# A change to a kernel

A Trainium2 kernel in raw Bass. Each change is traced through the code before it is run; then its result is given, and at the end why.

## The inputs

From the reference program:

~~~python
D_MODEL = 1024
BATCH = 1
SEQ = 256
DEPTH = 1
DEC_BATCH = 8
DEC_SEQ = 8
PAST_LEN = 1024
PAGE_SIZE = 128
HEAD_DIM = 64
N_HEADS = D_MODEL // HEAD_DIM
A_HEADS = N_HEADS // 2
B_HEADS = N_HEADS - A_HEADS
B_KV_HEADS = 2
B_GROUP = B_HEADS // B_KV_HEADS
A_PATTERNS = ((128, 1), (512, 4), (2048, 16))
A_BUF_MAX = 2048
CMP_LEN = 32
CMP_STRIDE = 16
CMP_HID = 256
SEL_BLOCK = 64
SEL_TOPN = 16
WIN = 512
BAND_BLOCK = 128
SEL_QBLOCK = 16
ROPE_THETA = 500000.0
ROT_DIM = HEAD_DIM // 4
ATTN_SCALE = HEAD_DIM ** -0.5
PEER_HEADS = 8
PEER_KEYS = 128
PEER_EXPERTS = PEER_KEYS * PEER_KEYS
PEER_DK = 256
PEER_TOPK = 16
PEER_CHUNK = 256
LN_EPS = 1e-5
DN_ALPHA = (2 * DEPTH) ** 0.25
DN_BETA = (8 * DEPTH) ** -0.25
PROJ_SIZES = (A_HEADS * HEAD_DIM,) * 3 + (B_HEADS * HEAD_DIM,) + (B_KV_HEADS * HEAD_DIM,) * 6 + (3 * B_HEADS,)
PROJ_DIM = sum(PROJ_SIZES)
kernel_name = 'hymba_longnet_nsa_peer'
~~~

The reference program's inputs, by name, type and shape:

~~~text
x_prompt: float32 [1, 256, 1024]
x_sample: float32 [8, 8, 1024]
cache_a_k: float32 [1, 8, 1024, 8, 64]
cache_a_v: float32 [1, 8, 1024, 8, 64]
cache_cmp_k: float32 [1, 80, 128, 2, 64]
cache_cmp_v: float32 [1, 80, 128, 2, 64]
cache_sel_k: float32 [1, 80, 128, 2, 64]
cache_sel_v: float32 [1, 80, 128, 2, 64]
cache_win_k: float32 [1, 8, 512, 2, 64]
cache_win_v: float32 [1, 8, 512, 2, 64]
page_table: int32 [8, 8]
w_in: float32 [1, 1024, 2840]
w_o: float32 [1, 1024, 1024]
cmp_pe_k: float32 [1, 32, 64]
cmp_w1_k: float32 [1, 2048, 256]
cmp_w2_k: float32 [1, 256, 64]
cmp_pe_v: float32 [1, 32, 64]
cmp_w1_v: float32 [1, 2048, 256]
cmp_w2_v: float32 [1, 256, 64]
ln1_g: float32 [1, 1024]
ln1_b: float32 [1, 1024]
ln2_g: float32 [1, 1024]
ln2_b: float32 [1, 1024]
peer_wq: float32 [1, 1024, 2048]
peer_k1: float32 [1, 8, 128, 128]
peer_k2: float32 [1, 8, 128, 128]
peer_u: float32 [1, 16384, 1024]
peer_v: float32 [1, 16384, 1024]
~~~

## The kernel

This version passes the check below. Parts that the changes do not touch are left out, as marked.

~~~python
from contextlib import ExitStack
import numpy as np
import concourse.bass as bass
from concourse import mybir
F32 = mybir.dt.float32
F32R = mybir.dt.float32r
BF16 = mybir.dt.bfloat16
I32 = mybir.dt.int32
U32 = mybir.dt.uint32
ALU = mybir.AluOpType
ACT = mybir.ActivationFunctionType
AX = mybir.AxisListType
class Names:
    pass
P = 128
D = 1024
KD = D // P
SEQ = 256
NB = 8
NT = 8
ROWS = SEQ + NB * NT
TILES = 3
RT = [P, P, NB * NT]
PAST = 1024
HD = 64
HEADS = 8
# ... lines 27 to 39 left out
WOFF = [KD * c for c in np.cumsum([0] + WCOLS).tolist()]
# ... lines 41 to 43 left out
NC_S = 63
# ... lines 45 to 48 left out
C0_W = P + 2 * TILES * HALF
# ... lines 50 to 54 left out
def project_block(nc, d, t, s):
    with ExitStack() as ctx:
        sb = lambda n, sh, dt=F32: ctx.enter_context(nc.sbuf_tensor(n, sh, dt))
        xT = t.big[:, 0:KD * ROWS].rearrange("p (k n) -> p k n", k=KD)
        xh, xl = sb("x_hi", [P, KD, HWC], F32R), sb("x_lo", [P, KD, SEQ], F32R)
# ... lines 60 to 63 left out
        hr = [hr2[:, 0], hr2[:, 1], t.OT[:].rearrange("p k n -> p (k n)")[:, 0:HR_W]]
        idle = sb("idle_columns", [P, 512], BF16)
        rt = t.big[:, BIG_RT:BIG_W2].rearrange("p (x g n) -> p x g n", x=4, g=ROPED)
        ps = [t.psum[:, i] for i in range(6)]
# ... lines 68 to 81 left out
        def _(sp):
# ... lines 83 to 86 left out
                if u >= 3:
                    sp.wait_ge(s["w_lo"], u - 2)
                sp.dma_start(w[u % 3][:, 0:c], d.w_in[:, WOFF[n] + x * c:WOFF[n] + (x + 1) * c]).then_inc(s[f"w_in{u % 3}"], 16)
                if (n, x) == (1, 0):
                    sp.dma_start(c0[:], d.c0).then_inc(s["c0"], 16)
                    sp.dma_start(t.pe, d.pe).then_inc(s["c0"], 16)
                    sp.dma_start(t.ptab[:], d.page_table).then_inc(s["ptab"], 16)
                if (n, x) == (2, 0):
                    sp.dma_start(t.w1k, d.w1k).then_inc(s["w1"], 16)
                if (n, x) == (3, 0):
                    sp.dma_start(t.w1v, d.w1v).then_inc(s["w1"], 16)
            sp.wait_ge(s["evac"], 3 * (nblk - 1))
            for i in range(TILES):
                sp.dma_start(d.o_kv[P * i:P * i + RT[i], :], hk[0:RT[i], i, 512:1024]).then_inc(s["out_kv"], 16)
            for i in range(TILES):
                r, o = RT[i], P * i
                sp.wait_ge(s["roped"], i + 1)
                sp.dma_start(d.o_ak[o:o + r, :], hr[i][0:r, HR_KA:HR_KS]).then_inc(s["out0"], 16)
                sp.dma_start(d.o_ksw[o:o + r, :], hr[i][0:r, HR_KS:HR_W]).then_inc(s["out0"], 16)
            sp.wait_ge(s["evac"], 3 * nblk)
            for i in range(TILES):
                sp.dma_start(d.o_av[P * i:P * i + RT[i], :], hk[0:RT[i], i, 0:512]).then_inc(s["out0"], 16)
            sp.wait_ge(s["out_kv"], 48)
            sp.wait_ge(s["out0"], 16 * 9)
        @block.tensor
        def _(pe):
            def turn(i):
                pe.wait_ge(s["c0"], 32)
                pe.wait_ge(s["roped"], i + 1)
# ... lines 116 to 121 stand in the diff
                                          ident[0:RT[i], 0:RT[i]])
                    mm.then_inc(s["turned"], 1)
            def turn_prompt(a):
                for i in range(2):
                    mm = pe.transpose(rows_turned[a][:, P * i:P * i + P], hk[:, i, HK_KC + P * a:HK_KC + P * a + P], ident)
                mm.then_inc(s["cmp_turn"], 1)
            pe.wait_ge(s["cmp_rp"], 1)
            for x in range(16):
                pe.matmul(t.psum[:, 7], idle[:, 0:P], idle[:], start=True, stop=True)
            for u, (n, x) in enumerate(steps):
                pe.wait_ge(s["w_lo"], u + 1)
                c = WCOLS[n]
                for i in range(TILES):
                    if n >= 2 and x == 0:
                        pe.wait_ge(s["evac"], 3 * (n - 2) + i + 1)
                    out = ps[3 * (n % 2) + i]
                    for k in range(2):
                        for y, (a, b) in enumerate(((xh, wh), (xh, wl), (xl, wh))[0:3 if i < 2 else 2]):
                            mm = pe.matmul(out[:, 0:c], a[:, 2 * x + k, P * i:P * i + P], b[:, u % 2, k * c:(k + 1) * c],
                                           start=(x + k + y == 0), stop=(x == 3 and k == 1 and y == (2 if i < 2 else 1)))
                    if x == 3 and i < 2:
                        mm.then_inc(s["proj"], 1)
                mm.then_inc(s["w_used"], 1)
            pe.wait_ge(s["c0"], 32)
            pe.wait_ge(s["evac"], 3 * (nblk - 1))
            for a in range(2):
                turn_prompt(a)
            for i in range(TILES):
                turn(i)
        @block.scalar
        def _(act):
            def evac(n):
                if n:
                    act.wait_ge(s["evac"], 3 * n)
                for i in range(TILES):
# ... lines 157 to 160 left out
                    if i == 2:
                        c = WCOLS[n]
                        act.activation(low[:, 0:c], ps[3 * (n % 2) + 2][64:P, 0:c], ACT.Copy).then_inc(s["h_low"], 1)
                        continue
                    src = ps[3 * (n % 2) + i]
                    for dst, a, b in places(n, i):
                        ins = act.activation(dst, src[:, a:b], ACT.Copy)
                    ins.then_inc(s["evac"], 1)
            for u, (n, x) in enumerate(steps):
                c = 2 * WCOLS[n]
                if n == 0:
                    k = slice(2 * x, 2 * x + 2)
                    act.wait_ge(s[f"x_in{x}"], 16)
                    act.activation(xh[:, k, 0:ROWS], xT[:, k], ACT.Copy)
# ... lines 175 to 177 left out
                act.activation(wh[:, u % 2, 0:c], w[u % 3][:, 0:c], ACT.Copy).then_inc(s["w_hi"], 1)
# ... lines 179 to 188 left out
            def own_pages(a):
                act.wait_ge(s["cmp_turn"], a + 1)
                for k in range(KVH):
                    for x in range(2):
                        src = rows_turned[a][k * HD:(k + 1) * HD].rearrange("p (w g r x) -> p x w r g", w=2, g=8, x=2)[:, x]
                        ins = act.activation(t.cpg[x * HD:(x + 1) * HD, 0, PAGES:PAGES + 2, a, k], src, ACT.Copy)
                ins.then_inc(s["cmp_rp"], 1)
            for i in range(TILES):
                for g in range(5):
                    u, n = 5 * i + g, 4 if g < 4 else 2
                    if u % 2:
                        act.wait_ge(s["turned"], u + 1)
                        act.activation(TT[:, 4 * g:4 * g + n, P * i:P * i + RT[i]], pt[u % 2][:, 0:n, 0:RT[i]], ACT.Copy).then_inc(s["turned_act"], 1)
# ... lines 202 to 204 left out
        def _(ve):
            cos = lambda i: c0[:, P + HALF * i:P + HALF * (i + 1)]
            sin = lambda i: c0[:, P + HALF * (TILES + i):P + HALF * (TILES + i + 1)]
# ... lines 208 to 218 left out
            def turned_out(i, parts):
                for g in parts:
                    u, n = 5 * i + g, 4 if g < 4 else 2
                    if u % 2:
                        continue
                    ve.wait_ge(s["turned"], u + 1)
                    ve.tensor_copy(TT[:, 4 * g:4 * g + n, P * i:P * i + RT[i]], pt[u % 2][:, 0:n, 0:RT[i]]).then_inc(s["turned_out"], 1)
            def evac_last(n):
                ve.wait_ge(s["h_low"], n + 1)
                ve.wait_ge(s["evac"], 3 * n + 2)
                for dst, a, b in places(n, 2):
                    ins = ve.scalar_tensor_tensor(dst, ps[3 * (n % 2) + 2][0:64, a:b], 1.0, low[:, a:b], ALU.mult, ALU.add)
# ... lines 231 to 267 left out
        def _(gp):
            gp.memset(idle[:], 0.0)
# ... lines 270 to 317 left out
def compress_block(nc, d, t, s):
    with ExitStack() as ctx:
# ... lines 320 to 328 left out
        pc = sb("smp_cmp", [64, NB, NC_S])
# ... lines 330 to 335 left out
        bank = lambda i: t.psum[:, i]
        ph = [bank(h)[:, 0:2 * (NG_ALL + 1)].rearrange("p (k n) -> p k n", k=KVH) for h in range(2)]
        po = bank(2)
        block = ctx.enter_context(nc.Block())
        pages, w1, w2 = t.cpg, [t.w1k, t.w1v], [t.w2k, t.w2v]
        hk, TT, OT, ident, ca = t.hk, t.TT, t.OT, t.c0[:, 0:P], t.ca
        units = [(b, a) for b in range(NB - 2) for a in range(2)] + [(b, a) for a in range(2) for b in (NB - 2, NB - 1)]
        blocks = lambda b: NC_S if b else NC_ALL
        NK = len(units) - 2
# ... lines 345 to 353 left out
        def _(sp):
# ... lines 355 to 382 left out
            sp.wait_ge(s["cmp_hid"], 2 * len(units))
            sp.dma_start(t.va[:, 1].rearrange("p j n -> p (j n)"), d.a_v[1]).then_inc(s["ld_v1"], 16)
        @block.gpsimd
        def _(gp):
# ... lines 387 to 402 left out
            for u in range(len(units)):
                if u:
                    gp.wait_ge(s["cmp_hid"], 2 * u)
                for x in range(4):
                    keep_copy(gp, d, s, 16 + 4 * u + x)
                for h in range(2):
                    for v in prompt_steps(u, h):
                        for x in range(4, 3 * NU // 4):
                            if last_reader(x - 4) == v:
                                q_diag(x)
        @block.tensor
        def _(pe):
            pe.wait_ge(s["w1"], 32)
            def hidden(u, h, part=range(CMP_W1)):
                b, a = units[u]
                if h == 0:
                    pe.wait_ge(s[f"cmp_pg{b % 2}"], 16 * PAGES * (b // 2 + 1))
                if u and part[0] == 0:
                    pe.wait_ge(s["cmp_gelu"], 2 * (u - 1) + h + 1)
                pages_n = PAGES if b else PAGES + 3
                n = 8 * pages_n
                for c in part:
                    rhs = pages[:, b % 2, 0:pages_n, a, :, c % 8, :].rearrange("p g k b -> p k g b")
                    o = ph[h][:, :, 1:1 + n] if c < 8 else ph[h][:, :, 0:n]
                    mm = pe.matmul(o.rearrange("p k (g b) -> p k g b", b=8), w1[a][:, c, h * P:(h + 1) * P], rhs,
                                   start=(c == 0), stop=(c == CMP_W1 - 1), skip_group_check=True)
                if part[-1] == CMP_W1 - 1:
                    mm.then_inc(s["cmp_hid"], 1)
            def second(u):
                b, a = units[u]
                n = blocks(b)
                if u == 0:
# ... lines 435 to 447 stand in the diff
                                               start=(h == 0), stop=(h == 1))
                mm.then_inc(s["cmp_second"], 1)
            def p_scores(u):
                i, c, k = PUNITS[u]
                n = prompt_shape(u)[0]
                if u >= 2:
                    pe.wait_ge(s["p_masked"], u - 1)
                pe.wait_ge(s["p_q"], prompt_queries(u) + 1)
                keys = {"A": TT[:, KA0 + c, 0:n], "cmp": t.kc[:, NB, 0:min(n, NC_P)], "sel": TT[:, KS0, 0:n], "win": TT[:, KW0, 0:n]}[k]
                for e in range(2):
                    mm = pe.matmul(bank(3 + u % 2)[:, 256 * e:256 * e + n], qd[:, prompt_queries(u) % 4, e, :], keys, start=True, stop=True)
                mm.then_inc(s["p_scores"], 1)
            def p_turn(u):
                n, nk, kr = prompt_shape(u)
                pe.wait_ge(s["p_weighed"], u + 1)
                if u >= 2:
                    pe.wait_ge(s["p_turned_out"], u - 1)
                for e in range(2):
                    for x in range(nk):
                        mm = pe.transpose(bank(5 + u % 2)[0:kr, (2 * e + x) * P:(2 * e + x + 1) * P], pp[:, u % 4, e, x * P:x * P + kr], ident)
                mm.then_inc(s["p_turned"], 1)
            def p_pv(u):
                i, c, k = PUNITS[u]
                n, nk, kr = prompt_shape(u)
                pe.wait_ge(s["p_turned_out"], u + 1)
                g = u // 4
                if k == "cmp" or g and k == "A":
                    pe.wait_ge(s["p_OT"], 2 * g + (k == "cmp"))
                for x in range(nk):
                    for e in range(2):
                        v = {"A": hk[:, x, (2 * c + e) * HD:(2 * c + e + 1) * HD], "cmp": t.vc[0:min(kr, NC_P), NB, e * HD:(e + 1) * HD],
# ... lines 479 to 483 left out
            def prompt(u, h):
                for v in prompt_steps(u, h):
                    if v == 0:
                        pe.wait_ge(s["cmp_done"], 1)
                    if v == 4:
                        pe.wait_ge(s["cmp_done"], 2)
# ... lines 490 to 495 left out
            def block_scores():
                pe.wait_ge(s["diag"], 12)
                pe.wait_ge(s["cmp_done"], NK)
                pe.wait_ge(s["p_OT"], NU // 2)
                for b in range(NB):
                    mm = pe.matmul(bank(3)[0:64, b * NC_S:(b + 1) * NC_S], qn[:, 0, b, :], t.kc[:, b, :], start=True, stop=True)
                mm.then_inc(s["i_mm"], 1)
            def block_turn():
                pe.wait_ge(s["i_pc"], 4)
                for b in range(NB):
                    mm = pe.transpose(bank(5)[0:NC_S, b * 64:(b + 1) * 64], pc[:, b, :], ident[0:64, 0:64])
                mm.then_inc(s["i_mm"], 1)
            def block_sums():
                pe.wait_ge(s["i_pc"], 5)
                for b in range(NB):
                    mm = pe.matmul(bank(4)[0:64, b * NSEL:(b + 1) * NSEL], pcT[:, b, :], ca[0:NC_S, CA_OV:CA_OV + NSEL], start=True, stop=True)
# ... lines 512 to 515 left out
            for u in range(len(units)):
# ... lines 517 to 535 left out
            second(len(units) - 1)
        @block.scalar
        def _(act):
# ... lines 539 to 545 left out
            def p_out(u):
# ... lines 547 to 552 left out
                act.activation(dst, src, ACT.Copy).then_inc(s["p_turned_out"], 1)
            def p_OT(u):
                i, c, k = PUNITS[u]
                act.wait_ge(s["p_pv"], u + 1)
                act.activation(OT[:, c + (0 if k == "A" else 4), P * i:P * i + P], bank(7)[:, 0:P], ACT.Copy).then_inc(s["p_OT"], 1)
            def gelu(u, h):
                b, a = units[u]
                n = blocks(b)
                act.wait_ge(s["cmp_hid"], 2 * u + h + 1)
                if b == 0:
                    act.wait_ge(s["cmp_bias"], 2 * a + h + 1)
                if u >= 2:
                    act.wait_ge(s["cmp_second"], u - 1)
                act.activation(hid[:, u % 2, h, :, 0:n], ph[h][:, :, 1:1 + n], ACT.Gelu_apprx_tanh,
                               bias=bias[:, a, h:h + 1]).then_inc(s["cmp_gelu"], 1)
            def prompt(u, h):
                for v in prompt_steps(u, h):
                    if 3 <= v < NU + 3:
                        p_out(v - 3)
                    if v >= 4 and PUNITS[v - 4][2] in ("A", "win"):
                        p_OT(v - 4)
                    if v < NU:
                        p_exp(v)
            for u in range(len(units)):
                gelu(u, 0)
                if u == NK + 1:
                    act.wait_ge(s["i_mm"], 2)
                    act.activation(pcT.rearrange("p b r -> p (b r)"), bank(5)[0:NC_S, :], ACT.Copy).then_inc(s["i_pc"], 1)
                prompt(u, 0)
                if u == NK:
                    act.wait_ge(s["i_pc"], 2)
                    act.activation(pc[:], pc[:], ACT.Exp).then_inc(s["i_pc"], 1)
                gelu(u, 1)
# ... lines 586 to 592 stand in the diff
                ve.wait_ge(s["diag_zero"], 4)
                for c in range(4):
                    for e in range(2):
                        h = slice(e * HD, (e + 1) * HD)
                        n = e * NT
                        ve.tensor_copy(qa[h, :, c, n:n + NT], TT[h, QA0 + c, SEQ:ROWS].rearrange("p (b t) -> p b t", t=NT)).then_inc(s["diag"], 1)
                for x, q0 in enumerate((QB0, QR0)):
                    for e in range(2):
                        h = slice(e * HD, (e + 1) * HD)
                        ve.tensor_copy(qn[h, x, :, e * 32:(e + 1) * 32].rearrange("p b (g t) -> p b g t", t=NT),
                                       TT[h, q0:q0 + G, SEQ:ROWS].rearrange("p g (b t) -> p b g t", t=NT)).then_inc(s["diag"], 1)
            def p_mask(u):
                i, c, k = PUNITS[u]
                n = prompt_shape(u)[0]
                ve.wait_ge(s["p_scores"], u + 1)
                if u >= 4:
                    ve.wait_ge(s["p_turned"], u - 3)
                base, w = {"A": (CA_PA, P), "cmp": (CA_PB, NC_P)}.get(k, (CA_PC, P))
                mask = ca[:, base + w * i:base + w * i + n].unsqueeze(1).broadcast_to([P, 2, n])
                v = pp[:, u % 4, :, 0:n]
                ve.scalar_tensor_tensor(v, bank(3 + u % 2).rearrange("p (e n) -> p e n", e=2)[:, :, 0:n], SCALE, mask, ALU.mult, ALU.add)\
                  .then_inc(s["p_masked"], 1)
                ve.wait_ge(s["p_masked"], u + 1)
                z = nm[:, 2 * u:2 * u + 2]
                if k != "cmp":
                    ve.tensor_reduce(z, v, AX.X, ALU.max, negate=True).then_inc(s["p_max"], 1)
                else:
                    j = (u // 4) + 1
                    ve.tensor_reduce(z, v, AX.X, ALU.max, negate=True).then_inc(s["p_cmax"], 1)
                    ve.wait_ge(s["p_cmax"], j)
# ... lines 623 to 644 left out
            def compressed(u):
                b, a = units[u]
                ve.wait_ge(s["cmp_second"], u + 1)
                if a == 0:
                    if b == 0:
                        ve.tensor_copy(t.kc[:, NB, 0:NC_P], po[:, 64:NC_ALL])
                    ve.tensor_copy(t.kc[:, b, :], po[:, 0:NC_S]).then_inc(s["cmp_done"], 1)
                else:
                    if b == 0:
                        ve.tensor_copy(t.vc[0:NC_P, NB, :], po[0:NC_P, P:2 * P])
                    ve.tensor_copy(t.vc[:, b, :], po[0:NC_S, 0:P]).then_inc(s["cmp_done"], 1)
# ... lines 656 to 669 left out
            over = lambda z: z.unsqueeze(2).broadcast_to([64, NB, NC_S])
            def block_weights():
                ve.wait_ge(s["i_mm"], 1)
                ve.tensor_scalar(pc[:].rearrange("p b n -> p (b n)"), bank(3)[0:64, 0:NB * NC_S], SCALE, None, ALU.mult).then_inc(s["i_dve"], 1)
# ... lines 674 to 705 left out
            for u in range(len(units)):
# ... lines 707 to 724 left out
def attention_block(nc, d, t, s, front):
    with ExitStack() as ctx:
# ... lines 727 to 745 left out
        hk, TT, OT, ident = t.hk, t.TT, t.OT, t.c0[:, 0:P]
        ca, gs = t.ca, t.gs
        bank = lambda i: t.psum[:, i]
        chunk = lambda b, n: 6 * b + n
        @block.sync
        def _(sp):
            wo = t.big[:].rearrange("p (k n) -> p k n", k=KD)
            def keys(b):
                if b < NB:
                    sp.wait_ge(s["s_scores"], chunk(b - 2, 3) + 1)
                    sp.dma_start(ka[:, b % 2], d.a_k[b]).then_inc(s[f"ld_ka{b % 2}"], 16)
                    sp.dma_start(kw[:, b % 2], d.w_k[b]).then_inc(s[f"ld_ka{b % 2}"], 16)
                else:
                    x = b - NB
                    sp.wait_ge(s["s_scores"], chunk(b - 2, 3) + 1)
                    for k in range(4 * x, 4 * x + 4, 2):
                        sp.dma_start(wo[:, k:k + 2], d.w_o[:, k:k + 2]).then_inc(s[f"ld_wo{x}"], 16)
# ... lines 763 to 786 left out
        def _(pe):
            def chunk_begin(b, n):
                q = chunk(b, n)
                if q >= 3:
                    pe.wait_ge(s["s_read"], q - 2)
# ... lines 792 to 831 left out
                    pe.transpose(o[0:NT, 320:384], z[:, SW + 512:SW + NKW], id64)
                    mm = pe.transpose(o[0:NT, 384:512], a[:, PAST:NKA], ident)
                mm.then_inc(s["s_turned"], 1)
            def values(b):
                q = b % 2
                pe.wait_ge(s["s_turned_out"], 4 * b + 4)
                pe.wait_ge(s[f"ld_v{q}"], 64 * (b // 2 + 1))
                if b >= 2:
                    pe.wait_ge(s["s_normed"], b - 1)
                o = bank(5 + q)
                sel, win, cmp = o[0:64, 2 * P:3 * P], o[64:P, 3 * P:4 * P], o[64:P, P:2 * P]
                for j in range(8):
                    mm = pe.matmul(sel, zB[:, q, j, :], t.pages[b % 3][:, j, 1, :], start=(j == 0), stop=False)
                    if j == 7:
                        mm.then_inc(s["s_sel_used"], 1)
                    if j < 4:
                        pe.matmul(win, zB[:, q, 8 + j, :], vw[:, q, j, :], start=(j == 0), stop=False)
                    if j == 4:
                        pe.matmul(win, zB[0:NT, q, 13, :], vn[:, q, 640:768], start=False, stop=True)
                    if j == 5:
                        pe.matmul(cmp, pcT[:, b, :], t.vc[:, b, :], start=True, stop=True)
                pe.matmul(sel, zB[0:NT, q, 12, :], vn[:, q, 512:640], start=False, stop=True)
                for j in range(9):
                    for c in range(4):
                        w, v = (zA[:, q, j, :], va[:, q, j, :]) if j < 8 else (zAn[:, q, :], vn[:, q, 0:512])
                        mm = pe.matmul(o[c * PR:(c + 1) * PR, 0:P], w[:, c * PR:(c + 1) * PR], v[:, c * P:(c + 1) * P], start=(j == 0), stop=(j == 8))
                mm.then_inc(s["s_pv"], 1)
            def turn_out(b):
                pe.wait_ge(s["s_normed"], b + 1)
                if b:
# ... lines 862 to 879 stand in the diff
                if b < NB:
# ... lines 881 to 886 stand in the diff
        def _(act):
            def s_exp(b, n):
                act.wait_ge(s["s_max"], 3 * b + n + 1)
                if n == 0:
                    v, z = sA[:, b % 2, :], stA[:, b, :]
                elif n == 1:
                    v, z = sB[:, b % 2, SW:SW + NKW], stB[:, b, 1, :]
                else:
                    v, z = sB[:, b % 2, SS:SS + NKA], stB[:, b, 0, :]
                act.activation(v, v, ACT.Exp, bias=z[:, 0:1], accum_out=z[:, 1:2]).then_inc(s["s_exp"], 1)
            def s_out(b, n):
                w, q = 4 * b + n, b % 2
                act.wait_ge(s["s_turned"], w + 1)
                if n == 0 and b >= 2:
                    act.wait_ge(s["s_pv"], b - 1)
                o = bank(3 + w % 2)
                if n < 2:
                    ins = act.activation(zA[:, q, 4 * n:4 * n + 4, :].rearrange("p j r -> p (j r)"), o, ACT.Copy)
                elif n == 2:
                    ins = act.activation(zB[:, q, 0:8, :].rearrange("p j r -> p (j r)"), o, ACT.Copy)
                else:
                    act.activation(zB[:, q, 8:12, :].rearrange("p j r -> p (j r)"), o[:, 0:256], ACT.Copy)
                    act.activation(zB[0:NT, q, 12:14, :].rearrange("p j r -> p (j r)"), o[0:NT, 256:384], ACT.Copy)
                    ins = act.activation(zAn[:, q, :], o[0:NT, 384:512], ACT.Copy)
                ins.then_inc(s["s_turned_out"], 1)
            def s_OT(b):
                act.wait_ge(s["s_out_turned"], b + 1)
                r = slice(SEQ + NT * b, SEQ + NT * (b + 1))
                o = bank(7)
                for e in range(2):
                    h = slice(e * HD, (e + 1) * HD)
                    act.activation(OT[h, 0:4, r], o[h, 0:P].rearrange("p (c q) -> p c q", c=4)[:, :, e * NT:(e + 1) * NT], ACT.Copy)
                    ins = act.activation(OT[h, 4:8, r], o[h, P:P + 64].rearrange("p (k g q) -> p k g q", k=KVH, g=G)[:, e], ACT.Copy)
# ... lines 920 to 930 left out
        def _(ve):
            read = lambda ins: ins.then_inc(s["s_read"], 1)
            def masked(b, n, dst, bk0, w, mask):
                r = dst.shape[0]
                return ve.scalar_tensor_tensor(dst, bank(chunk(b, n) % 3)[0:r, bk0:bk0 + w], SCALE, mask, ALU.mult, ALU.add)
            def negmax(b, n):
                ve.wait_ge(s["s_read"], chunk(b, [2, 3, 5][n]) + 1)
# ... lines 938 to 958 left out
            for b in range(NB):
                a, z = sA[:, b % 2, :], sB[:, b % 2, :]
                ve.wait_ge(s["s_scores"], chunk(b, 0) + 1)
# ... lines 962 to 966 left out
                for x in range(2):
                    ve.wait_ge(s["s_scores"], chunk(b, 1 + x) + 1)
# ... lines 969 to 971 left out
                ve.wait_ge(s["s_scores"], chunk(b, 3) + 1)
# ... lines 973 to 976 left out
                for x in range(2):
                    ve.wait_ge(s["s_scores"], chunk(b, 4 + x) + 1)
                    m = pen[:, b, 8 * x:8 * x + 8].unsqueeze(2).broadcast_to([64, 8, 64])
                    read(ve.scalar_tensor_tensor(z[:, SS + 512 * x:SS + 512 * (x + 1)].rearrange("p (j n) -> p j n", n=64),
                                                 bank(chunk(b, 4 + x) % 3)[64 * x:64 * x + 64].rearrange("p (j n) -> p j n", n=64), SCALE, m, ALU.mult, ALU.add))
# ... lines 982 to 995 left out
        self.s, self.first, self.order, self.x, self.psum, self.y, self.lnp, self.bn, self.mv = s, first, order, x, psum, y, lnp, bn, mv
    def turn(self, i):
        return self.first + self.order.index(i)
    def moments(self, ve, i, halves=None):
# ... lines 1000 to 1057 left out
def early_hidden(pe, t, s, n, u):
    if n >= 2:
        pe.wait_ge(s["hp_out"], n - 1)
    for k in range(KD):
        mm = pe.matmul(t.psum[:, 5 + 2 * (n % 2), 0:SEQ], u[:, k * P:(k + 1) * P], t.xT[:, k, 0:SEQ], start=(k == 0), stop=(k == KD - 1))
    mm.then_inc(s["hp_mm"], 1)
def early_out(act, d, t, s, n):
# ... lines 1065 to 1068 left out
    act.activation(t.hp[:, m], t.psum[:, 5 + 2 * m, 0:SEQ], ACT.Copy).then_inc(s["hp_out"], 1)
# ... lines 1070 to 1072 left out
def route_block(nc, d, t, s):
    with ExitStack() as ctx:
        sb = lambda n, sh, dt=F32: ctx.enter_context(nc.sbuf_tensor(n, sh, dt))
        wo = t.big[:].rearrange("p (k n) -> p k n", k=KD)
        xr = sb("x_rows", [P, TILES, D])
        ln = sb("ln1", [P, 2, D])
        wq = sb("wq_ring", [P, 4, KD, P])
# ... lines 1080 to 1097 left out
        ids = sb("expert_ids", [P, HU, TOPK])
        den = sb("gate_sum", [P, 2, HU])
        cT = sb("ids_turned", [P, SEQ])
        gT = sb("gates_turned", [P, SEQ])
        ii = sb("ids_int", [P, 2, SEQ], I32)
        ui = sb("row_ids_int", [P, 64], I32)
        bn = sb("ln1_bn", [P, 12])
        mv = sb("ln1_mv", [P, TILES, 4])
        io = sb("iota_pairs", [P, NPAIR])
        block = ctx.enter_context(nc.Block())
        OT, x1, ident = t.OT, t.x1, t.c0[:, 0:P]
        bank = lambda i: t.psum[:, i]
        def out_rows(i, h):
            r0 = 64 * h if i == 2 else 0
            return bank(2 * i + h)[r0:r0 + RT[i], :]
        norm = Norm(s, 0, [0, 1, 2], lambda i: xr[0:RT[i], i, :], out_rows, lambda i: x1[0:RT[i], i, :], ln, bn, mv)
        by_group = [[(0, 0), (1, 0)], [(0, 1), (1, 1)], [(0, 2), (1, 2), (2, 0)], [(0, 3), (1, 3), (2, 1)]]
        units = [x for g in by_group for x in g]
        head = lambda u: 8 * units[u][0] + 2 * units[u][1]
        after_unit = {4: 0, 5: 1, 6: 2}
        @block.sync
        def _(sp):
            for i in range(TILES):
                sp.dma_start(xr[0:RT[i], i, :], d.x_rows[P * i:P * i + RT[i], :]).then_inc(s["ld_xr"], 16)
            sp.dma_start(ln[:, 0, :], d.ln1_g.partition_broadcast(P)).then_inc(s["ld_xr"], 16)
            sp.dma_start(ln[:, 1, :], d.ln1_b.partition_broadcast(P)).then_inc(s["ld_xr"], 16)
            sp.dma_start(io[:], d.iota_pairs).then_inc(s["ld_ky"], 16)
            sp.dma_start(ky[:], d.peer_keys).then_inc(s["ld_ky"], 16)
            for j in range(HH):
                if j >= 4:
                    sp.wait_ge(s["q_mm"], j - 3)
                if j == 8:
                    sp.wait_ge(s["o_mm"], TILES)
                    for n in range(4):
                        load_early(sp, d, t, s, n)
                sp.dma_start(wq[:, j % 4], d.peer_wq[j]).then_inc(s[f"ld_wq{j % 4}"], 16)
            sp.wait_ge(s["ln_l"], TILES)
            sp.wait_ge(s["ln_r"], TILES)
            sp.dma_start(t.x1[64:P, 2, :], t.x1[0:64, 2, :]).then_inc(s["x1_twice"], 16)
            sp.dma_start(t.big[:, BIG_IOTA:BIG_IOTA + P], d.iota).then_inc(s["iota_in"], 16)
            sp.dma_start(t.big[:, 4 * D:5 * D], d.ln2_g.partition_broadcast(P)).then_inc(s["ld_ln2"], 16)
            sp.dma_start(t.big[:, 5 * D:6 * D], d.ln2_b.partition_broadcast(P)).then_inc(s["ld_ln2"], 16)
            for n in range(4, EARLY_R + 3):
                sp.wait_ge(s["hp_mm"], n - 3)
                load_early(sp, d, t, s, n)
        @block.tensor
        def _(pe):
            def early(n):
                pe.wait_ge(s[f"ld_p{n % 4}"], 16 * (n // 4 + 1))
                early_hidden(pe, t, s, n, t.big[:, n % 4 * D:(n % 4 + 1) * D])
# ... lines 1148 to 1155 stand in the diff
                for x in range(2 * i, 2 * i + 2):
                    pe.wait_ge(s["ln_r" if x % 2 else "ln_l"], i + 1)
                    if x >= 2:
                        pe.wait_ge(s["x_out"], x - 1)
                    for y in range(4):
                        k = 4 * (x % 2) + y
                        mm = pe.transpose(bank(6 + x % 2)[:, y * P:y * P + RT[i]], x1[0:RT[i], i, k * P:(k + 1) * P], ident[0:RT[i], 0:RT[i]])
                    mm.then_inc(s["x_turn"], 1)
            def queries(j, c):
# ... lines 1165 to 1171 stand in the diff
            turn(1)
            pe.wait_ge(s["x_out"], 4)
            for j in range(2):
                pe.wait_ge(s[f"ld_wq{j}"], 16)
                queries(j, slice(0, SEQ))
            turn(2)
            pe.wait_ge(s["x_out"], 6)
            for j in range(2):
                queries(j, slice(SEQ, ROWS)).then_inc(s["q_mm"], 1)
            pe.wait_ge(s["ld_ky"], 32)
            for g in range(4):
                for j in range(max(2, 4 * g), 4 * g + 4):
                    pe.wait_ge(s[f"ld_wq{j % 4}"], 16 * (j // 4 + 1))
                    pe.wait_ge(s["q_out"], j - 1)
                    queries(j, slice(0, ROWS)).then_inc(s["q_mm"], 1)
                pe.wait_ge(s["q_out"], 4 * g + 4)
                for i, l in by_group[g]:
                    u = units.index((i, l))
                    if u >= 2:
                        pe.wait_ge(s["sc_out"], u - 1)
                    for j in range(4):
                        for r0, q in ([(0, 4 * l + j)] if i < 2 else [(0, 4 * l + j), (64, 4 * l + 8 + j)]):
                            mm = pe.matmul(bank(2 + u % 2)[r0:r0 + RT[i], j * P:(j + 1) * P], qT[:, q, P * i:P * i + RT[i]], ky[:, q, :],
                                           start=True, stop=True)
                    mm.then_inc(s["sc_mm"], 1)
                    if u in after_unit:
                        early(after_unit[u])
            for n in range(len(after_unit), EARLY_T):
                early(n)
            pe.wait_ge(s["q_out"], HH)
            pe.wait_ge(s["x_out"], 6)
            pe.wait_ge(s["id_sum"], len(units))
# ... lines 1204 to 1212 left out
        def _(act):
            for i in range(TILES):
                norm.root(act, i)
                norm.scale(act, i)
                for x in range(2 * i, 2 * i + 2):
                    c = 4 * (x % 2)
                    act.wait_ge(s["x_turn"], x + 1)
                    act.activation(xT[:, c:c + 4, P * i:P * i + RT[i]], bank(6 + x % 2).rearrange("p (c q) -> p c q", q=P)[:, :, 0:RT[i]],
                                   ACT.Copy).then_inc(s["x_out"], 1)
            act.wait_ge(s["x_out"], 6)
            for g in range(4):
                for j in range(4 * g, 4 * g + 4):
                    act.wait_ge(s["q_mm"], j + 1)
                    act.activation(qT[:, j, :], bank(j % 2)[:, 0:ROWS], ACT.Copy).then_inc(s["q_out"], 1)
                for x in by_group[g]:
                    u = units.index(x)
# ... lines 1229 to 1231 left out
                    act.activation(sc[:, u % 3], bank(2 + u % 2).rearrange("p (j n) -> p j n", n=P), ACT.Copy).then_inc(s["sc_out"], 1)
                    if u in after_unit:
                        early_out(act, d, t, s, after_unit[u])
                if g == 0:
                    act.activation(t.x1h[:], xT[:, :, 0:SEQ], ACT.Copy).then_inc(s["x_hi"], 1)
# ... lines 1237 to 1243 left out
        def _(gp):
            gp.wait_ge(s["ld_xr"], 80)
            for i in range(TILES):
                norm.right(gp, i)
            gp.wait_ge(s["ln_r"], TILES)
            for u in range(len(units)):
# ... lines 1250 to 1256 left out
                    gp.tensor_tensor(cv[:, :, o:o + n], y[:, :, 1, 0:n], y[:, :, 0, a].unsqueeze(2).broadcast_to([P, 2, n]), ALU.add)
                gp.tensor_tensor(cv[:, :, POFF[8]:NPAIR], y[:, :, 0, 8:16], y[:, :, 1, 0].unsqueeze(2).broadcast_to([P, 2, 8]), ALU.add)\
                  .then_inc(s["pair_v"], 1)
                z = ixf[:, q].rearrange("p (h e) k -> p h e k", e=2)
                gp.wait_ge(s["ixf"], u + 1)
                if u >= 2:
                    gp.wait_ge(s["id_mul"], u - 1)
                gp.tensor_scalar(i128[:, q], z[:, :, 0, :], float(P), None, ALU.mult).then_inc(s["pr128"], 1)
                gp.wait_ge(s["pr128"], u + 1)
                for a in range(8):
                    n, o = PAIRS[a], POFF[a]
                    gp.tensor_tensor(ci[:, q, :, o:o + n], z[:, :, 1, 0:n], i128[:, q, :, a].unsqueeze(2).broadcast_to([P, 2, n]), ALU.add)
                gp.tensor_tensor(ci[:, q, :, POFF[8]:NPAIR], i128[:, q, :, 8:16], z[:, :, 1, 0].unsqueeze(2).broadcast_to([P, 2, 8]), ALU.add)\
                  .then_inc(s["pair"], 1)
                gp.wait_ge(s["pair"], u + 1)
                gp.wait_ge(s["id_eq"], u + 1)
                if u >= 2:
                    gp.wait_ge(s["id_sum"], u - 1)
                gp.tensor_tensor(pi[:, q].rearrange("p h k n -> p h n k"), eq[:, q], ci[:, q].unsqueeze(3).broadcast_to([P, 2, NPAIR, TOPK]), ALU.mult).then_inc(s["id_mul"], 1)
                if u < 8:
                    for x in range(2):
                        keep_copy(gp, d, s, 2 * u + x)
                if u == 0:
                    gp.wait_ge(s["x_hi"], 1)
                    gp.tensor_tensor(t.x1l[:], xT[:, :, 0:SEQ], t.x1h[:].bitcast(F32), ALU.subtract).then_inc(s["x_lo"], 1)
        @block.vector
        def _(ve):
            ve.wait_ge(s["ld_ky"], 32)
            ve.tensor_copy(iop[:], io[:].unsqueeze(2).broadcast_to([P, NPAIR, TOPK])).then_inc(s["g_den"], 1)
            ve.wait_ge(s["g_den"], 1)
            ve.wait_ge(s["ld_xr"], 80)
            for i in range(TILES):
                r = RT[i]
                ve.wait_ge(s["o_mm"], i + 1)
                norm.moments(ve, i)
                norm.centre(ve, i)
                norm.factors(ve, i)
                norm.left(ve, i)
            def top16(n, base, src, src2, vals, idxs, names):
                a, b, c = names
                for j in range(n):
                    ve.max(vals(j)[:, 0:8], src(j)).then_inc(s[a], 1)
                ve.wait_ge(s[a], base + n)
                for j in range(n):
                    ve.max_index(idxs(j)[:, 0:8], vals(j)[:, 0:8], src(j))
                    ve.match_replace(src2(j), vals(j)[:, 0:8], src(j), LOW).then_inc(s[b], 1)
                ve.wait_ge(s[b], base + n)
                for j in range(n):
                    ve.max(vals(j)[:, 8:16], src2(j)).then_inc(s[a + "b"], 1)
                ve.wait_ge(s[a + "b"], base + n)
                for j in range(n):
                    ve.max_index(idxs(j)[:, 8:16], vals(j)[:, 8:16], src2(j)).then_inc(s[c], 1)
            def ids_of(u):
                ve.wait_ge(s["id_mul"], u + 1)
                ve.tensor_reduce(ids[:, head(u):head(u) + 2], pi[:, u % 2], AX.X, ALU.add).then_inc(s["id_sum"], 1)
            for u in range(len(units)):
                q = u % 2
                ve.wait_ge(s["sc_out"], u + 1)
                if u >= 2:
                    ve.wait_ge(s["pair_v"], u - 1)
                    ve.wait_ge(s["pair"], u - 1)
                top16(4, 4 * u, lambda j: sc[:, u % 3, j], lambda j: sc2[:, j], lambda j: v[:, q, j], lambda j: ix[:, q, j],
                      ("top", "topr", "top2"))
                ve.wait_ge(s["top2"], 4 * (u + 1))
                ve.tensor_copy(ixf[:, q], ix[:, q]).then_inc(s["ixf"], 1)
                if u:
                    ids_of(u - 1)
# ... lines 1324 to 1344 left out
            ids_of(len(units) - 1)
# ... lines 1346 to 1350 left out
            ve.wait_ge(s["id_sum"], len(units))
# ... lines 1352 to 1371 left out
HWC = TILES * P
# ... lines 1373 to 1378 left out
def expert_block(nc, d, t, s):
    with ExitStack() as ctx:
# ... lines 1381 to 1394 left out
        E = t.OT[:].rearrange("p k n -> p (k n)")[:, 0:2 * GT * NE].rearrange("p (s r j) -> p s r j", s=2, r=GT)
# ... lines 1396 to 1401 left out
        half_sums = t.OT[:].rearrange("p k n -> p (k n)")
        acc, low = half_sums[:, 0:D], half_sums[0:64, D:2 * D]
        bn = sb("ln2_bn", [P, 12])
        mv = sb("ln2_mv", [P, TILES, 4])
        block = ctx.enter_context(nc.Block())
        bank = lambda i: t.psum[:, i]
# ... lines 1408 to 1411 left out
        norm = Norm(s, TILES, [2, 0, 1], x1, sums, x1, ln, bn, mv)
# ... lines 1413 to 1420 left out
        def _(sp):
# ... lines 1422 to 1468 left out
            for i in norm.order:
                for h, done in enumerate(("ln_l", "ln_r")):
                    c = (slice(0, LEFT[TILES + i]), slice(LEFT[TILES + i], D))[h]
# ... lines 1472 to 1475 left out
        def _(pe):
            pe.sem_inc(s["c_mm"], 2)
            pe.sem_inc(s["y_mm"], 1)
            def product1(n, q):
                pe.wait_ge(s["u_lo"], n + 1)
                pe.wait_ge(s["gelu"], n)
                for k in range(KD):
# ... lines 1483 to 1485 left out
                    mm = pe.matmul(H[:, 0:SEQ], ul[:, q, kc], x1h[:, k, :], start=False, stop=(k == KD - 1))
# ... lines 1487 to 1516 left out
            for g in range(GROUPS):
# ... lines 1518 to 1521 left out
                if g == 1:
                    pe.wait_ge(s["u_lo"], 1)
                    for k in range(KD):
# ... lines 1525 to 1527 left out
                        mm = pe.matmul(H[:, 0:SEQ], ul[:, 0, kc], x1h[:, k, :], start=False, stop=(k == KD - 1))
# ... lines 1529 to 1545 left out
        def _(act):
# ... lines 1547 to 1549 left out
            def u_hi(q, w):
                act.wait_ge(s[f"ld_u{q}"], w)
                act.activation(uh[:, q], us[:, q], ACT.Copy).then_inc(s["u_hi"], 1)
            def v_hi(p, q):
                act.wait_ge(s[f"ld_v2{q}"], (p - q) * 8 + 16)
                act.wait_ge(s["y_mm"], p + 1)
                act.activation(vh[:, q], vs[:, q], ACT.Copy).then_inc(s["v_hi"], 1)
            def W_out(c, g, r, q):
                act.wait_ge(s["c_mm"], c + 3)
                act.activation(W[:, g % 2, :, bass.ds(r, GT)], slot(q).rearrange("p (r j) -> p j r", j=NE), ACT.Copy)\
# ... lines 1560 to 1581 left out
            def body(i, p, k, n, half, left=NE):
# ... lines 1583 to 1585 left out
                act.activation(hwh[:, q, :], hw[:, q, :], ACT.Copy).then_inc(s["hw_hi"], 1)
# ... lines 1587 to 1589 left out
                if not half and k % 4 == UN - 1:
                    act.wait_ge(s["dots"], p + (DOTS0 + 1))
                    act.activation(hs[:, bass.ds(i * UP + (DOTS0 + k - 3), UN)], h4[:], ACT.Copy).then_inc(s["dots_kept"], 1)
# ... lines 1593 to 1738 left out
def constants():
# ... lines 1740 to 1742 left out
    for i in range(TILES):
# ... lines 1744 to 1746 left out
        c0[:, P + HALF * (TILES + i):P + HALF * (TILES + i + 1)] = np.sin(ang)
# ... lines 1748 to 1763 left out
    c, j = 16 * np.arange(NC_S)[:, None], 64 * np.arange(NSEL)[None, :]
    ca[0:NC_S, CA_OV:CA_OV + NSEL] = (c < j + 64) & (c + 32 > j)
# ... lines 1766 to 1770 left out
def layouts(x):
# ... lines 1772 to 1774 left out
    out["xT"] = rows.reshape(ROWS, KD, P).transpose(2, 1, 0)
# ... lines 1776 to 1778 left out
    qa, ka, va, qb, kc, vc, ks, vs, kw, vw, gl = [w[:, cut[i]:cut[i + 1]] for i in range(11)]
    pair = [h for g in range(G) for h in (g, g + G)]
    qb = qb.reshape(D, HEADS, HD)[:, pair].reshape(D, 512)
    blocks = [qb, qa, ka, np.concatenate([ks, kw, gl], 1), np.concatenate([kc, vc, vs, vw], 1), va]
    out["w_in"] = np.concatenate([b.reshape(KD, P, -1).transpose(1, 0, 2).reshape(P, -1) for b in blocks], 1)
# ... lines 1784 to 1792 left out
    wo = a["w_o"][0]
    wo = np.concatenate([wo[0:512], wo[512:].reshape(HEADS, HD, D)[pair].reshape(512, D)])
    out["w_o"] = wo.reshape(KD, P, D).transpose(1, 0, 2)
    for n in ("ln1_g", "ln1_b", "ln2_g", "ln2_b"):
        out[n] = a[n][0]
    out["peer_wq"] = a["peer_wq"][0].reshape(KD, P, HH, P).transpose(2, 1, 0, 3)
    out["peer_keys"] = np.stack([a["peer_k1"][0], a["peer_k2"][0]], 1).reshape(HH, P, P).transpose(2, 0, 1)
    out["peer_u"] = a["peer_u"][0].reshape(P, NE, KD, P).transpose(1, 3, 2, 0).reshape(NE, P, D)
# ... lines 1801 to 1812 left out
turned turned_out turned_act rope_c cmp_pg0 cmp_pg1 cmp_bias cmp_turn cmp_rp cmp_hid cmp_gelu cmp_second cmp_done""".split()
SEMS = """s_turned ptab ca gs ld_ka0 ld_ka1 ld_pg0 ld_pg1 ld_pg2 ld_v0 ld_v1 kept diag p_scores p_masked p_max p_cmax p_csum p_exp p_rec p_fac
p_turned p_turned_out p_pv diag_zero p_q p_weighed p_OT s_scores s_read s_max s_exp s_rec s_fac s_turned_out s_pv
s_sel_used s_branch s_normed s_out_turned s_OT i_pc i_mm i_dve i_sel i_pen ld_wo0 ld_wo1 ld_xr ld_ky ld_wq0 ld_wq1 ld_wq2
ld_wq3 o_mm x_turn x_out x_hi x_lo q_mm q_out sc_mm sc_out ln_sum ln_st ln_mean ln_var ln_root ln_fac ln_scaled ln_lg
# ... lines 1818 to 1822 left out
def build(nc, d, upto=9):
    with ExitStack() as ctx:
# ... lines 1825 to 1827 left out
        t.psum = ctx.enter_context(nc.psum_tensor("psum", [P, 8, 512], F32))
        t.c0 = sb("c0", [P, C0_W])
        t.OT = sb("OT", [P, KD, ROWS])
        t.big = sb("big", [P, KD * D])
        att = ctx.enter_context(ExitStack())
        ab = lambda n, sh, dt=F32: att.enter_context(nc.sbuf_tensor(n, sh, dt))
        t.hk = ab("h_keep", [P, TILES, HK_W])
        t.TT = ab("qk_turned", [P, NTT, ROWS])
        t.gates = ab("gates", [P, TILES, 24])
        t.kc = ab("kc", [P, NB + 1, NC_S])
        t.vc = ab("vc", [NC_S, NB + 1, P])
# ... lines 1839 to 1848 left out
        t.pcT = t.mid[0:NC_S, 3072:3584].rearrange("p (b r) -> p b r", b=NB)
# ... lines 1850 to 1867 left out
        t.x1 = sb("x1", [P, TILES, D])
        t.xT = sb("x1T", [P, KD, ROWS])
        t.hp = sb("early_hidden", [P, 2, SEQ])
        t.x1h, t.x1l = sb("x1_hi", [P, KD, SEQ], F32R), sb("x1_lo", [P, KD, SEQ], F32R)
# ... lines 1872 to 1879 left out
def kernel(**inputs):
# ... lines 1881 to 1897 left out
    kc, vc, vs, vw = [o["o_kv"][:, P * i:P * (i + 1)] for i in range(4)]
# ... lines 1899 to 1905 left out
    return (y[:SEQ].reshape(1, SEQ, D), y[SEQ:].reshape(NB, NT, D),
            old(o["o_ak"]), old(o["o_av"]), old(kc), old(vc), old(ks), old(vs), old(kw), old(vw),
            join(a_k, o["o_ak"]), join(a_v, o["o_av"]), new(kc), new(vc), new(ks), new(vs),
            join(w_k, kw), join(w_v, vw))
~~~

## The check

Each version is built for the chip and then run in the instruction-level simulator with its race detector on. The run must end, and the outputs must be finite and agree with the reference within bounds. A version can fail by a data race, a semaphore race, a deadlock, NaN or inf, wrong values, a read of memory that it has not written, or a refusal by the build. The simulator fills memory that was never written with NaN and refuses most reads of bytes that still belong to an earlier tile.

## Change 1, to the kernel above

~~~diff
--- before.py
+++ after.py
@@ -116,6 +116,7 @@
                 for g in range(5):
                     u = 5 * i + g
                     if u >= 2:
+                        pe.matmul(ps[2], idle[:, 0:P], idle[:], start=True, stop=True)
                         pe.wait_ge(s["turned_act" if u % 2 else "turned_out"], u // 2)
                     for c in range(4 if g < 4 else 2):
                         mm = pe.transpose(pt[u % 2][:, c, 0:RT[i]], hr[i][0:RT[i], (4 * g + c) * P:(4 * g + c + 1) * P],
@@ -435,13 +436,14 @@
                     pe.wait_ge(s["w2"], 32)
                 pe.wait_ge(s["cmp_gelu"], 2 * (u + 1))
                 if u:
-                    pe.wait_ge(s["cmp_done"], u)
+                    pe.wait_ge(s["cmp_done"], u - (u == len(units) - 1))
                 if a == 0:
                     for k in range(KVH):
                         for h in range(2):
                             mm = pe.matmul(po[k * HD:(k + 1) * HD, 0:n], w2[0][:, h, :], hid[:, u % 2, h, k, 0:n], start=(h == 0), stop=(h == 1))
                 else:
                     for x, (c0, c1) in enumerate([(0, NC_S)] if b else [(0, NC_S), (64, NC_ALL)]):
+                        x += u == len(units) - 1
                         for k in range(KVH):
                             for h in range(2):
                                 mm = pe.matmul(po[0:c1 - c0, x * P + k * HD:x * P + (k + 1) * HD], hid[:, u % 2, h, k, c0:c1], w2[1][:, h, :],
@@ -586,7 +588,8 @@
                 prompt(u, 1)
             for u in (len(units) - 2, len(units) - 1):
                 act.wait_ge(s["cmp_second"], u + 1)
-                act.activation(t.vc[:, units[u][0], :], po[0:NC_S, 0:P], ACT.Copy).then_inc(s["cmp_done"], 1)
+                c = P * (u == len(units) - 1)
+                act.activation(t.vc[:, units[u][0], :], po[0:NC_S, c:c + P], ACT.Copy).then_inc(s["cmp_done"], 1)
         @block.vector
         def _(ve):
             def sample_queries():
@@ -862,18 +865,19 @@
                     pe.wait_ge(s["s_OT"], b)
                 pe.transpose(bank(7)[:, 0:P], oA[:, b % 2, :], ident)
                 pe.transpose(bank(7)[:, P:P + 64], oB[:, b % 2, :], ident[0:64, 0:64]).then_inc(s["s_out_turned"], 1)
-            def first_output():
-                pe.wait_ge(s["s_read"], chunk(NB - 1, 3) + 1)
+            def first_outputs(part):
+                if part == 0:
+                    pe.wait_ge(s["s_read"], chunk(NB - 1, 4) + 1)
                 wo = t.big[:].rearrange("p (k n) -> p k n", k=KD)
-                for k in range(KD):
-                    if k % 4 == 0:
-                        pe.wait_ge(s[f"ld_wo{k // 4}"], 32)
-                    pe.matmul(bank(0), OT[:, k, 0:P], wo[:, k, 0:512], start=(k == 0), stop=(k == KD - 1))
+                pe.wait_ge(s[f"ld_wo{part}"], 32)
+                for h in range(2):
+                    for k in range(4 * part, 4 * part + 4):
+                        pe.matmul(bank(h), OT[:, k, 0:P], wo[:, k, 512 * h:512 * (h + 1)], start=(k == 0), stop=(k == KD - 1))
             for b in range(NB + 2):
                 if b < NB:
                     scores(b)
                 if b == NB + 1:
-                    first_output()
+                    first_outputs(1)
                 if 1 <= b <= NB:
                     for n in range(4):
                         turn(b - 1, n)
@@ -881,6 +885,8 @@
                     sel_scores(b)
                 if b >= 2:
                     turn_out(b - 2)
+                if b == NB:
+                    first_outputs(0)
                 if 1 <= b <= NB:
                     values(b - 1)
         @block.scalar
@@ -1148,8 +1154,6 @@
             def out(i):
                 r = slice(P * i, P * i + RT[i])
                 for h, k in [(h, k) for h in range(2) for k in range(KD)] if i < 2 else [(h, k) for k in range(KD) for h in range(2)]:
-                    if i == 0 and h == 0:
-                        continue
                     mm = pe.matmul(out_rows(i, h), OT[:, k, r], wo[:, k, 512 * h:512 * (h + 1)], start=(k == 0), stop=(k == KD - 1))
                 mm.then_inc(s["o_mm"], 1)
             def turn(i):
@@ -1165,7 +1169,6 @@
                 for k in range(KD):
                     mm = pe.matmul(bank(j % 2)[:, c], wq[:, j % 4, k, :], xT[:, k, c], start=(k == 0), stop=(k == KD - 1))
                 return mm
-            out(0)
             out(1)
             turn(0)
             out(2)
~~~

### Trace

1. The hunks in order.
 - project_block `turn`: for u >= 2, adds an idle matmul into `ps[2]` (PSUM bank 2) before the `turned_act`/`turned_out` wait.
 - compress_block `second`: the last unit waits `cmp_done` one lower, and `x += 1` moves its output from columns 0:128 of `po` (bank 2) to 128:256.
 - compress_block, scalar tail: the last copy to `t.vc` reads `po[0:NC_S, 128:256]`.
 - attention_block: `first_output` (bank 0 only) becomes `first_outputs(part)`, on banks 0 and 1 in two halves of k. Part 0 runs at b == 8 and part 1 at b == 9. The `s_read` bound rises from chunk(7, 3) + 1 to chunk(7, 4) + 1.
 - route_block `out`: the skip of (i, h) = (0, 0) goes.
 - route_block tensor program: the call `out(0)` goes.

2. Idle matmul. `turn` follows `pe.wait_ge(s["evac"], 3 * (nblk - 1))`. WCOLS is left out, but `layouts` concatenates six blocks, so the bound is 15. Block 4 owns banks 0 to 2 and block 5 owns banks 3 to 5. In `evac_last(4)` Vector waits for `h_low` >= 5 and `evac` >= 14 and then reads the lower half of bank 2. The next count, 15, therefore covers both readers of bank 2. The operand `idle` is bf16 and was memset by gpsimd. The same operands already feed the sixteen matmuls behind the `cmp_rp` wait, and the output is one full fp32 bank. Seen from u = 2 to 14, that is 13 matmuls, each with start and stop, and no reader of bank 2.

3. Could `pt` or `rows_turned` lie in bank 2? Their definitions are in the lines left out (68 to 81), so this stays undecided and no fault is counted from it.

4. Units of `second`. `units` is 12 pairs for b = 0..5, then (6,0), (7,0), (6,1), (7,1), giving 16 units and NK = 14. Unit 15 is (7,1). It now waits `cmp_done` >= 14 where it waited 15. Its single x is 1, so it writes `po[0:63, 128:256]`. The scalar copy for u = 15 reads c = 128, the same columns, after `cmp_second` >= 16. Unit 14 writes columns 0:128 and is read with c = 0. The addresses match and the values are right as far as bytes go.

5. Can the lower wait on `cmp_done` be met by the wrong increments? Scalar's first tail increment needs `cmp_second` >= 15, which comes from `second(14)`, and that waits for `cmp_done` >= 14. The first 14 are therefore the earlier units' increments, and the semaphore count is sound.

6. Is Scalar's read for unit 14 ordered with PE's write for unit 15? PE waits for `cmp_gelu` >= 32, the increment of `gelu(15, 1)`. On Scalar the copy of unit 14 follows `gelu(15, 1)` in program order and waits only for `cmp_second` >= 15. Neither side now waits for the other: `cmp_done` >= 15 was the edge and it is gone. The bytes are disjoint (columns 0:128 against 128:256), but both accesses are in bank 2 on quadrants 0 and 1. The Trainium skill's PSUM page states that a TensorE write and a ScalarE read of one bank and quadrant in the same cycle collide, even at disjoint columns. This is a real hazard. It needs the two accesses to overlap in time, and the simulator must watch banks rather than bytes.

7. `first_outputs`, banks. chunk(7, 3) = 45 is in bank 0, 46 in bank 1 and 47 in bank 2. `s_read` >= 47 covers chunks 45 and 46, so banks 0 and 1 are drained. By then `turn(7, n)` has been issued, and it needs the exponentials, so Vector is past the reads of batch 7 without depending on `values(7)`. No cycle arises here.

8. `first_outputs`, operands. Part 0 waits for `ld_wo0` >= 32: `keys(8)` issues two DMAs (k = 0 and 2) for 32. Part 1 waits for `ld_wo1` the same way. OT columns 0:128 are written by `p_OT` in the earlier block, while `s_OT` writes columns from 256 up. The placement of the `keys` calls is left out. Part 0 starts at k = 0 in each bank and part 1 continues at k = 4..7 with stop at k = 7. Between them come `values(7)` in bank 6 and no printed write to bank 0 or 1. The accumulation is intact.

9. Route block, data. Tile 0 is complete in banks 0 and 1, which is what `out_rows(0, h)` names. Removing both the skip and `out(0)` loses no product. The removed call also held an increment:
 `mm.then_inc(s["o_mm"], 1)`
stands at the end of `out(i)`. `first_outputs` has no increment of any kind.

10. Count `o_mm`. Before: `out(0)`, `out(1)`, `out(2)` give 3. After: `out(1)` gives 1 and `out(2)` gives 2. The waits are unchanged: Vector has `ve.wait_ge(s["o_mm"], i + 1)` for i = 0, 1, 2, and sync has `sp.wait_ge(s["o_mm"], TILES)` with TILES = 3.

11. Run it. PE issues `out(1)`, so `o_mm` = 1. Vector passes i = 0 and produces the left part of tile 0; gpsimd and Scalar follow. PE's `turn(0)` passes, `out(2)` makes `o_mm` = 2, and Vector passes i = 1. PE's `turn(1)` then waits for `ln_l`/`ln_r` >= 2, which arrive. At i = 2 Vector waits for `o_mm` >= 3.

12. Can a third increment come from somewhere else? After `turn(1)` PE issues `queries` for j = 0 and 1, which carry no `o_mm`, and then `turn(2)`, which waits for `ln_l` >= 3. That needs Vector's tile 2. Vector waits on PE's missing increment and PE waits on Vector. Sync also stops at j == 8 in its weight loop. If an unseen line gave an extra increment, the earlier version would have counted 4 against waits of 1 to 3, releasing Vector before `out(2)` had ended. The passing counts therefore fit exactly three calls of `out`.

13. Side effect of the same loss. Vector's wait of 1 for tile 0 is now met by `out(1)`. PE matmuls complete in program order, so tile 0 is ready by then, and tile 1's wait is met by `out(2)`. Data for these two tiles is safe; only the third wait is unreachable.

14. Weighing. The missing `o_mm` increment stops Vector, PE and sync on every schedule. The bank 2 overlap at unit 15 lies earlier in the run and would be named as a race if the detector compares whole banks and the accesses meet, so it is the main rival. The certain fault is the hang in the route block: the forecast is a deadlock on `o_mm` >= 3.

Verdict before the run: it deadlocks (chance of passing: 2 in 100).

### Result

The version failed with a data race.

~~~text
PsumBankConflict: PSUM bank conflict (core 0): Activation READ(psum) and the earlier PE WRITE(psum) both use PSUM bank 2, partitions 0-31, and nothing orders them: the earlier instruction is PE instruction #1316 and engine Activation is only synchronized with PE instructions through #1312.
Prior Instruction I-3521 :  PE Matmult out=[dt.float32@psum_set+1216:[[4096, 63], [1, 64]]] in=[dt.float32@rope_then_samples_set+4016:[[4608, 128], [1, 64]], dt.float32@cmp_hidden_set+553:[[632, 128], [1, 63]]] start_tensor_calc=False stop_tensor_calc=True tile_size=(128, 64) tile_position=(0, 0)  update:S[cmp_second]++1
Current Instruction I-3847 : ACT Activation wait:S[cmp_second]>=15 out=[dt.float32@vc_set+768:[[1152, 63], [1, 128]]] in=[dt.float32@psum_set+1024:[[4096, 63], [1, 128]], 0, 1, 0] func=ActivationFunctionType.Copy  update:S[cmp_done]++1
~~~

## Trying a fix

Step 6 found this: PE #1316 is `second(15)`, writing +1216, column 192 of bank 2; I-3847 copies unit 14 from +1024. Columns differ, quadrants do not. Rows 64 to 126 separate them. Steps 10 to 12's missing `o_mm` increment is restored too.

~~~diff
--- before.py
+++ after.py
@@ -444,8 +444,8 @@
                 else:
                     for x, (c0, c1) in enumerate([(0, NC_S)] if b else [(0, NC_S), (64, NC_ALL)]):
-                        x += u == len(units) - 1
+                        r = 64 * (u == len(units) - 1)
                         for k in range(KVH):
                             for h in range(2):
-                                mm = pe.matmul(po[0:c1 - c0, x * P + k * HD:x * P + (k + 1) * HD], hid[:, u % 2, h, k, c0:c1], w2[1][:, h, :],
+                                mm = pe.matmul(po[r:r + c1 - c0, x * P + k * HD:x * P + (k + 1) * HD], hid[:, u % 2, h, k, c0:c1], w2[1][:, h, :],
                                                start=(h == 0), stop=(h == 1))
                 mm.then_inc(s["cmp_second"], 1)
@@ -589,6 +589,6 @@
             for u in (len(units) - 2, len(units) - 1):
                 act.wait_ge(s["cmp_second"], u + 1)
-                c = P * (u == len(units) - 1)
-                act.activation(t.vc[:, units[u][0], :], po[0:NC_S, c:c + P], ACT.Copy).then_inc(s["cmp_done"], 1)
+                r = 64 * (u == len(units) - 1)
+                act.activation(t.vc[:, units[u][0], :], po[r:r + NC_S, 0:P], ACT.Copy).then_inc(s["cmp_done"], 1)
         @block.vector
         def _(ve):
@@ -1156,4 +1156,6 @@
                 for h, k in [(h, k) for h in range(2) for k in range(KD)] if i < 2 else [(h, k) for k in range(KD) for h in range(2)]:
                     mm = pe.matmul(out_rows(i, h), OT[:, k, r], wo[:, k, 512 * h:512 * (h + 1)], start=(k == 0), stop=(k == KD - 1))
+                    if (i, h, k) == (1, 0, 0):
+                        mm.then_inc(s["o_mm"], 1)
                 mm.then_inc(s["o_mm"], 1)
             def turn(i):
~~~

Unit 14 keeps quadrants 0 and 1; unit 15 uses 2 and 3, whose last reader is covered by `cmp_done` >= 14. The first matmul of `out(1)` follows tile 0's products on PE, so its increment brings `o_mm` to 3 in all. The copy from partition 64 to 0 has a printed precedent in `low`. The left-out loading order around `first_outputs(0)` remains the main risk. Chance of passing: 83 in 100.

The patched version passed the check.

The pass confirms that quadrants 2 and 3 satisfy the check for unit 15 (no run on a chip was made). The patch cures the conflict: the wait stays lowered and the overlap is kept, with other rows in place of other columns. The `o_mm` edit passed only together with the rest, so neither the predicted hang nor that edit was tested alone. The loading order that the forecast feared did no harm here. That `cmp_done` >= 14 covers the last reader of quadrants 2 and 3 rests on the calls of `compressed`, which stand in lines left out.

## Why change 1 failed

The rule goes by bank and quadrant, not by bytes, as the message and the Trainium skill's PSUM page have it. Before the change, `pe.wait_ge(s["cmp_done"], u)` asked for 15, and the fifteenth increment is Scalar's own copy of unit 14, so the write followed the read.

A chip is exposed too: that page measures TensorE writes against ScalarE reads as `PSUM_COLLISION` at disjoint columns as well, with wrong data for colliding reads, when the accesses overlap in time. How often they would here is not run.

The trace in hindsight. Step 6 found the pair and the lost edge, but its condition that the two accesses overlap in time holds for the chip, not for the check. Step 14 went wrong: it let the bank overlap count only if the accesses "meet" and ranked the hang in the route block above it. The checker asks whether anything orders the two, so this conflict was just as certain, and it stands in `compress_block`, ahead of `route_block`. The waits that step 6 had read settled that before the run.

The hang of steps 10 to 12 stands by the count: two calls of `out` give 2 against a wait for 3. The failing run stopped earlier, and the patched version supplies the third increment, so no run shows the hang. One detail of step 12 is false: sync would stop at j == 4, not at j == 8, because `sp.wait_ge(s["q_mm"], j - 3)` asks there for 1 and PE raises `q_mm` only after `turn(2)`.

To carry over. When a change drops a wait because two engines now use different columns of a PSUM tensor, check whether the columns still share a bank and quadrant, and treat an unordered pair there as a certain failure of the race check. Rank such a pair by its place in the program against any later hang.
